# A change to a kernel

A Trainium2 kernel in Tile. Each change is traced through the code before it is run; then its result is given, and at the end why.

## The inputs

From the reference program:

~~~python
D_MODEL = 1024
BATCH = 1
SEQ = 2048
DEPTH = 1
N_HEADS = 16
HEAD_DIM = D_MODEL // N_HEADS
N_MIXERS = 2
CHUNK = 64
LEFT_CHUNKS = 8
BAND = (LEFT_CHUNKS + 1) * CHUNK
REL_CLIP = 128
N_REL = (CHUNK - 1) + REL_CLIP + 1
Q_BLOCK = 128
D_FF = int(math.ceil(D_MODEL * 8 / 3 / 256) * 256)
N_A_LAYERS = (DEPTH + N_MIXERS - 1) // N_MIXERS
RMS_EPS = 1e-6
kernel_name = "hybrid_chunkattn_stickbreak_trunk"
_drawn_inputs = setup_inputs
def setup_inputs(seed: int = 0) -> dict:
    key = jax.random.key(seed)
    ks = jax.random.split(key, 12)
    d, f = D_MODEL, D_FF
    nrm = lambda k, shape, fan: jax.random.normal(k, shape, jnp.float32) * (fan ** -0.5)
    gain = lambda k: 1.0 + 0.02 * jax.random.normal(k, (DEPTH, d), jnp.float32)
    return {
        "x": jax.random.normal(ks[0], (BATCH, SEQ, d), jnp.float32),
        "g_pre_mix": gain(ks[1]),
        "g_post_mix": gain(ks[2]),
        "w_qkv": nrm(ks[3], (DEPTH, d, 3 * d), d),
        "w_o": nrm(ks[4], (DEPTH, d, d), d),
        "rel_bias": 0.5 * jax.random.normal(ks[5], (N_A_LAYERS, N_HEADS, N_REL), jnp.float32),
        "g_pre_ffn": gain(ks[6]),
        "g_post_ffn": gain(ks[7]),
        "w_gate": nrm(ks[8], (DEPTH, d, f), d),
        "w_up": nrm(ks[9], (DEPTH, d, f), d),
        "w_down": nrm(ks[10], (DEPTH, f, d), f),
    }
def setup_inputs(seed=0):
    import zlib
    import numpy as np
    out = dict(_drawn_inputs(seed))
    spreads = {}
    factors = {'g_post_mix': 3.414, 'g_pre_ffn': 3.305, 'g_post_ffn': 4.957}
    for name, (base, spread) in spreads.items():
        noise = np.random.default_rng([zlib.crc32(name.encode()), seed]).standard_normal(out[name].shape)
        drawn = base * np.exp(spread * noise) if base else spread * noise
        out[name] = __import__('jax').numpy.asarray(drawn.astype(out[name].dtype))
    for name, factor in factors.items():
        out[name] = (out[name] * factor).astype(out[name].dtype)
    return out
~~~

## The kernel

This version passes the check below. Parts that the changes do not touch are left out, as marked.

~~~python
# ... lines 1 to 3 stand in the diff
from concourse import mybir
from concourse._compat import with_exitstack
from concourse.masks import make_identity
F32 = mybir.dt.float32
F32R = mybir.dt.float32r
AF = mybir.ActivationFunctionType
ALU = mybir.AluOpType
PSUM = bass.MemoryType.PSUM
DRAM = bass.MemoryType.DRAM
P = 128
D = 1024
SEQ = 2048
NH = 16
NPAIR = NH // 2
DFF = 2816
KT = D // P
HALF = 512
GROUP = 2 * HALF
NG = SEQ // GROUP
NF = DFF // P
# ... lines 24 to 26 left out
EPS = 1e-6
BIG = 1.0e38
C512 = 0.216
C256 = 0.110
QK_COST = 2 * KT * 3 * C512
V_COST = 4 * KT * 3 * C256
@with_exitstack
def trunk(
    ctx: ExitStack,
    tc: tile.TileContext,
    x: bass.AP,
    gains: bass.AP,
    w_a: bass.AP,
    w_o: bass.AP,
    rel_bias: bass.AP,
    w_gu: bass.AP,
    w_d: bass.AP,
    out: bass.AP,
):
    nc = tc.nc
    pe, act, dve, pool, sp = nc.tensor, nc.scalar, nc.vector, nc.gpsimd, nc.sync
    const = ctx.enter_context(tc.tile_pool(name="const", bufs=1))
    dram = ctx.enter_context(tc.tile_pool(name="dram", bufs=1, space=DRAM))
    wp = ctx.enter_context(tc.tile_pool(name="wp", bufs=2))
    hp = ctx.enter_context(tc.tile_pool(name="hp", bufs=2))
    xp = ctx.enter_context(tc.tile_pool(name="xp", bufs=2))
    ps = ctx.enter_context(tc.tile_pool(name="ps", bufs=2, space=PSUM))
    ident = const.tile([P, P], F32, name="ident")
    make_identity(nc, ident)
    neg_half = const.tile([P, 1], F32, name="neg_half")
    dve.memset(neg_half, -0.5)
    ones = const.tile([P, P], F32, name="ones")
    dve.memset(ones, 1.0)
    gt = const.tile([P, 4, KT], F32, name="gt")
    sp.dma_start(gt, gains)
    PRE_MIX, POST_MIX, PRE_FFN, POST_FFN = range(4)
    x1_d = [dram.tile([P, KT, HALF], F32, name=f"x1_{i}") for i in range(2 * NG)]
# ... lines 64 to 70 stand in the diff
        dve.memset(ext, 0.0)
        sp.dma_start(ext[:, 64 : 64 + N_REL], rel_bias)
        dve.tensor_copy(
            ext[:, 64 + N_REL :],
            ext[:, 63 + N_REL : 64 + N_REL].to_broadcast([NH, EXT - 64 - N_REL]),
        )
        sp.dma_start(ext_d, ext)
    plan = []
    for g in range(NG):
        plan += [w_a[n] for n in range(3 * NPAIR // 2)]
        plan += [w_o[c] for c in range(4)] * 2
    for g in range(NG):
        for c in range(NF // 2):
            plan += [w_gu[2 * c], w_gu[2 * c + 1], w_d[c]]
    ready = []
    def fetch():
        n = len(ready)
        if n == len(plan):
            return
        hi = wp.tile([P, 2048], F32R, tag="whi", name=f"whi_{n}")
        lo = wp.tile([P, 2048], F32R, tag="wlo", name=f"wlo_{n}")
        for c in range(2):
            s = slice(c * 1024, c * 1024 + 1024)
            raw = wp.tile([P, 1024], F32, tag="raw", name=f"raw_{n}_{c}", bufs=1)
            sp.dma_start(raw, plan[n][:, s])
            act.activation(hi[:, s], raw, AF.Copy)
            dve.tensor_tensor(lo[:, s], raw, hi[:, s].bitcast(F32), op=ALU.subtract)
        ready.append((hi, lo))
    taken = [0]
    def take(kk, ahead=True):
        n = taken[0]
        taken[0] += 1
        if len(ready) == n:
            fetch()
        if ahead:
            fetch()
        return tuple(w.rearrange("p (k c) -> p k c", k=kk) for w in ready[n])
    def products(pt, a_hi, a_lo, b_hi, b_lo, first, last):
# ... lines 109 to 188 stand in the diff
    ats = {}
    qs, ks, vs, bias = {}, {}, {}, {}
    def bias_tile(h):
        t = phase["ap"].tile([P, 640], F32, tag="bias", name=f"bias{h}", bufs=3)
        e = ext_d[h : h + 1, 0:1]
        sp.dma_start(t, bass.AP(tensor=e.tensor, offset=e.offset, ap=[[1, P], [1, 640]]))
        pool.memset(t[0:64, 0:64], -BIG)
        pool.memset(t[64:128, 576:640], -BIG)
        return t
    def v_job(g, s, j, whi, wlo):
        ap, ht = phase["ap"], hts[s]
        if s == 0 and g > 0:
            v = ap.tile([P, 4, 256], F32, tag="v", name=f"vh_{g}_{j}", bufs=5)
            sp.dma_start(v, vhist_d[g - 1][j])
            vs[g, -1, j] = v
        v = ap.tile([P, 4, 256], F32, tag="v", name=f"v_{g}_{s}_{j}", bufs=5)
        for t2 in range(2):
            pt = ps.tile([P, 2, 256], F32, tag="mm", name="pv_")
            for u in range(2):
                c = slice((2 * t2 + u) * P, (2 * t2 + u) * P + P)
                for k in range(KT):
                    products(
                        pt[:, u, :], ht[:, 0, k, c], ht[:, 1, k, c], whi[:, k, :], wlo[:, k, :],
                        k == 0, k == KT - 1,
                    )
                    yield 3 * C256
            act.activation(v[:, 2 * t2 : 2 * t2 + 2, :], pt, AF.Copy)
# ... lines 216 to 228 stand in the diff
            for k in range(KT):
                products(
# ... lines 231 to 260 stand in the diff
        def __init__(self, g, s, p):
            self.g, self.s, self.p = g, s, p
            self.prev = (g, s) != (0, 0)
            self.sc = {}
            self.pT = None
        def blocks(self, ib):
            if not self.prev:
                return [(r, r) for r in range(ib + 1)]
            return [(r, 4 - ib + r if r <= ib else r - 1 - ib) for r in range(5)]
        def scores(self, ib):
            g, s, p = self.g, self.s, self.p
            ap = phase["ap"]
            if (g, p, "bias") not in bias:
                bias[g, p, "bias"] = [bias_tile(2 * p + h) for h in range(2)]
            q, kk = qs[g, s, p], ks[g, p]
            low, cols = heads[0], slice(ib * P, ib * P + P)
            if self.prev:
                n, k0 = 640, s * HALF + ib * P
                cuts = [(P, 512, 768), (768, 1024, 1408)]
            else:
                n, k0 = (ib + 1) * P, HALF
                cuts = [(0, n), (512, 512 + n)]
            st = phase["psa"].tile([P, 3 * HALF], F32, tag="S", name="st", bufs=1)
            for h in range(2):
                c0 = cuts[h][0]
                for a, b in zip(cuts[h][:-1], cuts[h][1:]):
                    key = slice(k0 + a - c0, k0 + b - c0)
                    pe.matmul(st[:, a:b], q[:, h, cols], kk[:, h, key], start=True, stop=False)
                    pe.matmul(st[:, a:b], q[low, 2 + h, cols], kk[low, h, key], start=False, stop=True)
            for h in range(2):
                c0 = cuts[h][0]
                sc = scratch("sc")
                nmax = ap.tile([P, 1], F32, tag="nmax", name="nmax", bufs=4)
                rows = ap.tile([P, 2], F32, tag="rows", name="rows", bufs=4)
# ... lines 295 to 308 left out
        def transposed(self, ib, fill):
            if self.pT is None:
                t = xp.tile([P, 10 * HALF], F32, tag="big", name="pT", bufs=1)
                self.pT = t.rearrange("p (h r q) -> p h r q", h=2, r=5)
            cols = slice(ib * P, ib * P + P)
            sc = [self.sc.pop((ib, h)) for h in range(2)]
            blocks = self.blocks(ib)
            for h in range(2):
                part = blocks[:4]
                tt = phase["psa"].tile([P, 4, P], F32, tag="tt", name="tt", bufs=2)
                for u, (r, b) in enumerate(part):
                    pe.transpose(tt[:, u, :], sc[h][:, b * P : b * P + P], ident)
                dst = self.pT[:, h, 0 : len(part), cols]
                if h == 0:
                    dve.tensor_copy(dst, tt[:, : len(part), :])
                else:
                    act.activation(dst, tt[:, : len(part), :], AF.Copy)
            fill()
            if self.prev:
                r, b = blocks[4]
                tt = phase["psa"].tile([P, 4, P], F32, tag="tt", name="tt", bufs=2)
                for h in range(2):
                    pe.transpose(tt[:, h, :], sc[h][:, b * P : b * P + P], ident)
                dve.tensor_copy(self.pT[:, :, 4, cols], tt[:, 0:2, :])
        def output(self):
            g, s, p = self.g, self.s, self.p
            j = p // 2
            cur = vs[g, s, j]
            before = (vs[g, 0, j] if s else vs.get((g, -1, j))) if self.prev else None
            terms = [(0, cur, 0, 0, HALF)]
            for r in range(1, 5 if self.prev else 4):
                if self.prev:
                    terms.append((r, before, r - 1, 0, r * P))
                if r < 4:
                    terms.append((r, cur, r, r * P, HALF))
            po = phase["psa"].tile([P, HALF], F32, tag="po", name="po", bufs=1)
            for n, (r, v, kb, c0, c1) in enumerate(terms):
                for h in range(2):
                    c = (p % 2) * P + h * 64
                    pe.matmul(
                        po[heads[h], c0:c1], v[:, kb, c : c + 64], self.pT[:, h, r, c0:c1],
                        start=n == 0, stop=n == len(terms) - 1,
                    )
            if p < NPAIR - 1:
                ot = xp.tile([P, HALF], F32, tag="io", name="ot", bufs=3)
                dve.tensor_copy(ot, po)
                sp.dma_start(attn_d[2 * g + s][p], ot)
            else:
                at = ats[g, s]
                act.activation(at[:, 0, p, :], po, AF.Copy)
# ... lines 359 to 492 stand in the diff
                    said.add(("qk", g, s, p))
                if p % 2 == 0:
                    vw = take(KT)
                    for s in range(2):
# ... lines 497 to 577 stand in the diff
    ctx.enter_context(tc.manual_schedule(engines={mybir.EngineType.PE}))
    phase["ap"] = stack_a.enter_context(tc.tile_pool(name="ap", bufs=2))
    phase["psa"] = stack_a.enter_context(tc.tile_pool(name="psa", bufs=2, space=PSUM))
    work = dense()
    spent = [0.0]
    owed = [0.0]
    def fill(t):
        owed[0] += t
        while owed[0] > 0:
            c = next(work)
            if c is None:
                owed[0] = 0.0
# ... lines 590 to 603 stand in the diff
        for p in range(NPAIR):
            seq = []
            if p == 0:
                seq = [("qk", 1), ("v", 1)]
            else:
                seq = [("qk", 0), ("qk", 1)] + ([("v", 0), ("v", 1)] if p % 2 == 0 else [])
            for kind, s in seq:
                total += QK_COST if kind == "qk" else V_COST
                i = 2 * p + s
                due.append((4 * i - 1.4 if kind == "qk" else 4 * i + 4, total))
        slots = 8 * NPAIR
        for t in range(-1, slots):
            left = [(c - spent[0]) / max(d - t, 0.5) for d, c in due if c > spent[0]]
            rate = max(left + [3.8])
            if t + 1 < slots:
                job = jobs[(t + 1) // 4]
                until(("qk", g, job.s, job.p))
                job.scores((t + 1) % 4)
            fill(0.25 * rate)
            if t > 0 and t % 4 == 0:
                jobs[t // 4 - 1].output()
                i = t // 4 - 1
                fill(0.2 * rate)
# ... lines 627 to 641 stand in the diff
    import numpy as np
    a = {k: np.asarray(v) for k, v in inputs.items()}
    def rows(w):
        return np.transpose(w.reshape(-1, P, w.shape[1]), (1, 0, 2))
    wqkv, wo, wg, wu, wd = (rows(a[n][0]) for n in ("w_qkv", "w_o", "w_gate", "w_up", "w_down"))
    slabs = []
    for p in range(NPAIR):
        slabs.append(
            np.concatenate([wqkv[:, :, P * p : P * p + P], wqkv[:, :, D + P * p : D + P * p + P]], axis=2)
        )
        if p % 2 == 0:
            c = 2 * D + P * p
            slabs.append(wqkv[:, :, c : c + 256])
    gu = [
        np.concatenate([wg[:, :, P * f : P * f + P], wu[:, :, P * f : P * f + P]], axis=2) for f in range(NF)
    ]
    gains = np.stack([a[n][0] for n in ("g_pre_mix", "g_post_mix", "g_pre_ffn", "g_post_ffn")])
    return {
        "x": np.transpose(a["x"].reshape(SEQ // HALF, HALF, KT, P), (0, 3, 2, 1)),
        "gains": np.transpose(gains.reshape(4, KT, P), (2, 0, 1)),
# ... lines 662 to 665 left out
        "w_d": np.stack([wd[:, 2 * c : 2 * c + 2, :].reshape(P, 2048) for c in range(NF // 2)]),
    }
def kernel(**inputs):
    import numpy as np
    import concourse.bacc as bacc
    from concourse.bass_utils import run_bass_kernel_spmd
# ... lines 672 to 674 left out
    for name in _INS:
        v = np.ascontiguousarray(laid[name])
        arrays[f"in_{name}"] = v
        args.append(nc.dram_tensor(f"in_{name}", v.shape, mybir.dt.from_np(v.dtype), kind="ExternalInput").ap())
# ... lines 679 to 684 left out
~~~

## The check

Each version is built for the chip and then run in the instruction-level simulator with its race detector on. The run must end, and the outputs must be finite and agree with the reference within bounds. A version can fail by a data race, a semaphore race, a deadlock, NaN or inf, wrong values, a read of memory that it has not written, or a refusal by the build. The simulator fills memory that was never written with NaN and refuses most reads of bytes that still belong to an earlier tile. Tile gives a tile its slot at its first write; tiles of one tag take their slots in the order in which the code first writes them, while other ready work may be reordered; a deadlock over slots is found when the kernel is built.

## Change 1, to the kernel above

~~~diff
--- before.py
+++ after.py
@@ -1,3 +1,4 @@
+from collections import deque
 from contextlib import ExitStack
 import concourse.bass as bass
 import concourse.tile as tile
@@ -64,7 +65,7 @@
     attn_d = [[dram.tile([P, HALF], F32, name=f"attn_{p}_{i}") for p in range(NPAIR)] for i in range(2 * NG)]
     khist_d = [[dram.tile([P, 2, HALF], F32, name=f"kh_{p}_{g}") for p in range(NPAIR)] for g in range(NG - 1)]
     vhist_d = [[dram.tile([P, 4, 256], F32, name=f"vh_{j}_{g}") for j in range(NPAIR // 2)] for g in range(NG - 1)]
-    n_bounce = [0]
+    n_bounce, n_ht = [0], [0]
     ext_d = dram.tile([NH, EXT], F32, name="ext_d")
     with tc.tile_pool(name="extp", bufs=1) as extp:
         ext = extp.tile([NH, EXT], F32, name="ext")
@@ -109,80 +110,133 @@
         pe.matmul(pt, a_hi, b_hi, start=first, stop=False)
         pe.matmul(pt, a_hi, b_lo, start=False, stop=False)
         pe.matmul(pt, a_lo, b_hi, start=False, stop=last)
+    later = deque()
+    credit = [0.0]
+    def tick(w):
+        credit[0] += w
+        while later and credit[0] >= later[0][0]:
+            cost, step = later.popleft()
+            credit[0] -= cost
+            step()
+        if not later:
+            credit[0] = 0.0
+    def drain():
+        while later:
+            later.popleft()[1]()
+    def pause(w):
+        return [(w, lambda: None)]
     def scratch(name):
         return xp.tile([P, 640], F32, tag="sc", name=name, bufs=4)
-    def add_square(src, total, first, eng):
+    def add_square(src, total, first, eng, sq=None):
         if first:
             act.activation(total, src, AF.Square)
             return
-        sq = scratch("sq")[:, :HALF]
+        if sq is None:
+            sq = scratch("sq")[:, : src.shape[-1]]
         act.activation(sq, src, AF.Square)
         eng.tensor_tensor(total, total, sq, op=ALU.add)
-    def rstd_rows(total, dst, near=False):
-        pt = ps.tile([P, 4, P], F32, tag="mm", name="pssq")
-        for b in range(4):
-            pe.transpose(pt[:, b, :], total[:, b * P : b * P + P], ident)
-        m = const.tile([P, 4], F32, tag="ms", name="ms", bufs=2)
-        dve.reduce_sum(m, pt, axis=mybir.AxisListType.X)
-        dve.tensor_scalar(m, m, 1.0 / D, EPS, op0=ALU.mult, op1=ALU.add)
-        r = const.tile([P, 4], F32, tag="rs", name="rs", bufs=2)
-        pool.tensor_tensor(r, m, neg_half.to_broadcast([P, 4]), op=ALU.pow)
-        if near:
+    def rstd_steps(total, dst, near=False, keep=None, bank=None):
+        nb = total.shape[-1] // P
+        bank = bank or (lambda name: ps.tile([P, 4, P], F32, tag="mm", name=name))
+        r = {}
+        def by_token():
+            pt = bank("pssq")
+            for b in range(nb):
+                pe.transpose(pt[:, b, :], total[:, b * P : b * P + P], ident)
+            m = const.tile([P, 4], F32, tag="ms", name="ms", bufs=2)
+            dve.reduce_sum(m[:, :nb], pt[:, :nb, :], axis=mybir.AxisListType.X)
+            dve.tensor_scalar(m[:, :nb], m[:, :nb], 1.0 / D, EPS, op0=ALU.mult, op1=ALU.add)
+            r[0] = const.tile([P, 4], F32, tag="rs", name="rs", bufs=2) if keep is None else keep
+            pool.tensor_tensor(r[0][:, :nb], m[:, :nb], neg_half.to_broadcast([P, nb]), op=ALU.pow)
+            if near:
+                return
+            d = dram.tile([4, P], F32, name=f"rstd_{n_bounce[0]}")
+            n_bounce[0] += 1
+            sp.dma_start(d.rearrange("b t -> t b"), r[0])
+            e = d[0:1, 0:1]
+            sp.dma_start(dst, bass.AP(tensor=e.tensor, offset=e.offset, ap=[[0, P], [1, HALF]]))
+        def spread():
             diag = scratch("diag")[:, :HALF].rearrange("p (b t) -> p b t", b=4)
-            pt = ps.tile([P, 4, P], F32, tag="mm", name="prs")
-            for b in range(4):
-                dve.tensor_scalar(diag[:, b, :], ident, r[:, b : b + 1], 1.0, op0=ALU.mult, op1=ALU.mult)
+            pt = bank("prs")
+            for b in range(nb):
+                dve.tensor_scalar(diag[:, b, :], ident, r[0][:, b : b + 1], 1.0, op0=ALU.mult, op1=ALU.mult)
                 pe.matmul(pt[:, b, :], ones, diag[:, b, :], start=True, stop=True)
-            act.activation(dst, pt.rearrange("p b t -> p (b t)"), AF.Copy)
-            return
-        d = dram.tile([4, P], F32, name=f"rstd_{n_bounce[0]}")
-        n_bounce[0] += 1
-        sp.dma_start(d.rearrange("b t -> t b"), r)
-        e = d[0:1, 0:1]
-        sp.dma_start(dst, bass.AP(tensor=e.tensor, offset=e.offset, ap=[[0, P], [1, HALF]]))
+            act.activation(dst, pt[:, :nb, :].rearrange("p b t -> p (b t)"), AF.Copy)
+        return [(1.0, by_token)] + (pause(4.0) + [(1.0, spread)] if near else [])
     class Prep:
-        def __init__(self, src, gain):
-            self.src, self.gain = src, gain
-        def load(self, eng=None):
+        def __init__(self, s, src, gain):
+            self.s, self.src, self.gain = s, src, gain
+        def buffer(self):
             t = xp.tile([P, 10 * HALF], F32, tag="big", name="prep", bufs=1)
             self.t = t.rearrange("p (k c) -> p k c", k=10)
-            for k in range(KT):
-                sp.dma_start(self.t[:, k, :], self.src[:, k, :])
-                add_square(self.t[:, k, :], self.t[:, 8, :], k == 0, eng or pool)
+            self.total, self.r = self.t[:, 8, :], self.t[:, 9, :]
+        def load(self, eng=None, w=2.0):
+            def one(k):
+                def go():
+                    if k == 0:
+                        self.buffer()
+                    sp.dma_start(self.t[:, k, :], self.src[:, k, :])
+                    add_square(self.t[:, k, :], self.total, k == 0, eng or pool)
+                return w, go
+            return [one(k) for k in range(KT)]
+        def rstd(self, near=False, bank=None):
+            return [(0.0, lambda: later.extendleft(reversed(rstd_steps(self.total, self.r, near, bank=bank))))]
+        def load_only(self):
+            def one(k):
+                def go():
+                    if k == 0:
+                        t = self.r
+                        self.buffer()
+                        self.r = t
+                    sp.dma_start(self.t[:, k, :], self.src[:, k, :])
+                return 1.0, go
+            return [one(k) for k in range(KT)]
+        def norm(self):
+            def one(k):
+                def go():
+                    h = self.t[:, k, :]
+                    dve.scalar_tensor_tensor(
+                        h, h, gt[:, self.gain, k : k + 1], self.r, op0=ALU.mult, op1=ALU.mult
+                    )
+                return 1.0, go
+            return [one(k) for k in range(KT)]
+        def split(self, w=1.0):
+            def one(k):
+                def go():
+                    if k == 0:
+                        self.ht = ht_tile(self.s)
+                        hts[self.s] = self.ht
+                    h = self.t[:, k, :]
+                    act.activation(self.ht[:, 0, k, :], h, AF.Copy)
+                    dve.tensor_tensor(
+                        self.ht[:, 1, k, :], h, self.ht[:, 0, k, :].bitcast(F32), op=ALU.subtract
+                    )
+                return w, go
+            return [one(k) for k in range(KT)]
+    def ht_tile(s):
+        n_ht[0] += 1
+        return hp.tile([P, 2, KT, HALF], F32R, tag=f"ht{s}", name=f"ht_{n_ht[0]}", bufs=1)
+    class Post:
+        def __init__(self, y, total, gain, res, dst):
+            self.y, self.total, self.gain, self.res, self.dst = y, total, gain, res, dst
+        def square(self, dt, src, eng=None, sq=None):
+            add_square(src, self.total, dt == 0, eng or pool, sq)
         def rstd(self, near=False):
-            rstd_rows(self.t[:, 8, :], self.t[:, 9, :], near)
-        def norm(self):
-            for k in range(KT):
-                h = self.t[:, k, :]
-                dve.scalar_tensor_tensor(
-                    h, h, gt[:, self.gain, k : k + 1], self.t[:, 9, :], op0=ALU.mult, op1=ALU.mult
-                )
-        def split(self, name):
-            ht = hp.tile([P, 2, KT, HALF], F32R, tag="ht", name=name)
-            for k in range(KT):
-                h = self.t[:, k, :]
-                act.activation(ht[:, 0, k, :], h, AF.Copy)
-                dve.tensor_tensor(ht[:, 1, k, :], h, ht[:, 0, k, :].bitcast(F32), op=ALU.subtract)
-            return ht
-    class Post:
-        def __init__(self, y, nrm, gain, res, dst, first=0):
-            self.first = first
-            self.y, self.gain, self.res, self.dst = y, gain, res, dst
-            self.total = nrm
-        def square(self, dt, src, eng=None):
-            add_square(src, self.total, dt == 0, eng or pool)
-        def rstd(self, near=False):
-            rstd_rows(self.total, self.total, near)
-        def write(self, eng=None):
-            for dt in range(KT):
-                y = self.y[self.first + dt]
-                io = xp.tile([P, HALF], F32, tag="io", name="res", bufs=3)
-                sp.dma_start(io, self.res[:, dt, :])
-                dve.scalar_tensor_tensor(
-                    y, y, gt[:, self.gain, dt : dt + 1], self.total, op0=ALU.mult, op1=ALU.mult
-                )
-                (eng or pool).tensor_tensor(io, io, y, op=ALU.add)
-                sp.dma_start(self.dst[:, dt, :], io)
+            return rstd_steps(self.total, self.total, near)
+        def write(self, w=2.0, eng=None):
+            def one(dt):
+                def go():
+                    y = self.y[dt]
+                    n = y.shape[-1]
+                    io = xp.tile([P, HALF], F32, tag="io", name="res", bufs=3)[:, :n]
+                    sp.dma_start(io, self.res[:, dt, :])
+                    dve.scalar_tensor_tensor(
+                        y, y, gt[:, self.gain, dt : dt + 1], self.total, op0=ALU.mult, op1=ALU.mult
+                    )
+                    (eng or pool).tensor_tensor(io, io, y, op=ALU.add)
+                    sp.dma_start(self.dst[:, dt, :], io)
+                return w, go
+            return [one(dt) for dt in range(KT)]
     heads = (slice(0, 64), slice(64, 128))
     phase = {}
     hts = {}
@@ -216,13 +270,8 @@
         vs[g, s, j] = v
         if s == 1 and g + 1 < NG:
             sp.dma_start(vhist_d[g][j], v)
-    def qk_job(g, s, p, whi, wlo, start=None, middle=None, end=None):
-        if start:
-            start()
-        ap, ht = phase["ap"], hts[s]
-        q = ap.tile([P, 4, HALF], F32R, tag="q", name=f"q_{g}_{s}_{p}", bufs=2)
-        here = slice((s + 1) * HALF, (s + 2) * HALF)
-        a, b = heads
+    def qk_job(g, s, p, whi, wlo):
+        ht = hts[s]
         for which in range(2):
             pt = ps.tile([P, HALF], F32, tag="mm", name="pqk")
             c = slice(which * P, which * P + P)
@@ -231,30 +280,30 @@
                     pt, whi[:, k, c], wlo[:, k, c], ht[:, 0, k, :], ht[:, 1, k, :], k == 0, k == KT - 1
                 )
                 yield 3 * C512
-                if which == 0 and k == KT // 2 and middle:
-                    middle()
-            if which == 1 and end:
-                end()
             t = xp.tile([P, HALF], F32, tag="io", name="t", bufs=3)
             act.activation(t, pt, AF.Copy, scale=(0.125, 1.0)[which])
-            if which == 0:
-                for h, own in enumerate(heads):
-                    act.activation(q[a, h, :], t[own, :], AF.Copy)
-                    dve.tensor_tensor(q[a, 2 + h, :], t[own, :], q[a, h, :].bitcast(F32), op=ALU.subtract)
-                    pool.tensor_scalar(q[b, h, :], t[own, :], 1.0, 1.0, op0=ALU.mult, op1=ALU.mult)
-            else:
-                if s == 0:
-                    kk = ap.tile([P, 2, 3 * HALF], F32R, tag="k", name=f"k_{g}_{p}", bufs=2)
-                    ks[g, p] = kk
-                    if g > 0:
-                        sp.dma_start(kk[:, :, 0:HALF].bitcast(F32), khist_d[g - 1][p])
-                kk = ks[g, p]
-                for h, own in enumerate(heads):
-                    act.activation(kk[a, h, here], t[own, :], AF.Copy)
-                    dve.tensor_tensor(
-                        kk[b, h, here], t[own, :], kk[a, h, here].bitcast(F32), op=ALU.subtract
-                    )
-        qs[g, s, p] = q
+            keep_qk(g, s, p, which, t)
+    def keep_qk(g, s, p, which, t):
+        ap = phase["ap"]
+        a, b = heads
+        if which == 0:
+            q = ap.tile([P, 4, HALF], F32R, tag="q", name=f"q_{g}_{s}_{p}", bufs=2)
+            qs[g, s, p] = q
+            for h, own in enumerate(heads):
+                act.activation(q[a, h, :], t[own, :], AF.Copy)
+                dve.tensor_tensor(q[a, 2 + h, :], t[own, :], q[a, h, :].bitcast(F32), op=ALU.subtract)
+                pool.tensor_scalar(q[b, h, :], t[own, :], 1.0, 1.0, op0=ALU.mult, op1=ALU.mult)
+            return
+        here = slice((s + 1) * HALF, (s + 2) * HALF)
+        if s == 0:
+            kk = ap.tile([P, 2, 3 * HALF], F32R, tag="k", name=f"k_{g}_{p}", bufs=2)
+            ks[g, p] = kk
+            if g > 0:
+                sp.dma_start(kk[:, :, 0:HALF].bitcast(F32), khist_d[g - 1][p])
+        kk = ks[g, p]
+        for h, own in enumerate(heads):
+            act.activation(kk[a, h, here], t[own, :], AF.Copy)
+            dve.tensor_tensor(kk[b, h, here], t[own, :], kk[a, h, here].bitcast(F32), op=ALU.subtract)
         if s == 1 and g + 1 < NG:
             sp.dma_start(khist_d[g][p], kk[:, :, here].bitcast(F32))
     class Attend:
@@ -359,134 +408,191 @@
                 dve.tensor_tensor(at[:, 1, p, :], po, at[:, 0, p, :].bitcast(F32), op=ALU.subtract)
             said.add(("pv", g, s, p))
     def gather(g, s):
-        at = hp.tile([P, 2, KT, HALF], F32R, tag="ht", name=f"at_{g}_{s}")
+        at = ht_tile(s)
         for p in range(NPAIR - 1):
             a = xp.tile([P, HALF], F32, tag="io", name="al", bufs=3)
             sp.dma_start(a, attn_d[2 * g + s][p])
             act.activation(at[:, 0, p, :], a, AF.Copy)
             dve.tensor_tensor(at[:, 1, p, :], a, at[:, 0, p, :].bitcast(F32), op=ALU.subtract)
         ats[g, s] = at
-    def o_half(g, s, at_step):
+    def o_half(g, s, beside, at):
         while (g, s) not in ats:
             yield None
-        at = ats[g, s]
+        src = ats[g, s]
         ap = phase["ap"]
+        i = 2 * g + s
         tag, per, bufs = (("k", 6, 2), ("v", 2, 5))[s]
         y = []
         def more():
-            t = ap.tile([P, per * HALF], F32, tag=tag, name=f"y_{len(y)}", bufs=bufs)
+            t = ap.tile([P, per * HALF], F32, tag=tag, name=f"y_{i}_{len(y)}", bufs=bufs)
             y.extend(t.rearrange("p (k c) -> p k c", k=per)[:, n, :] for n in range(per))
-        more()
-        i = 2 * g + s
-        post = Post(y, y[0], POST_MIX, x[i], x1_d[i], 1)
+        def total():
+            if s == 0:
+                more()
+                return y.pop(0), y.pop(0)
+            return ap.tile([P, HALF], F32, tag="nrm", name=f"nrm_{i}", bufs=1), None
+        sums, sq = total()
+        post = Post(y, sums, POST_MIX, x[i], x1_d[i])
+        posts[g, s] = post
         for dt in range(KT):
             if dt % 2 == 0:
                 whi, wlo = take(KT)
-            if dt in at_step:
+            if dt == at:
                 while ("pv", g, 1, NPAIR - 1) not in said:
                     yield None
-                at_step[dt]()
+                later.extend(beside)
             pt = ps.tile([P, HALF], F32, tag="mm", name="py")
             c = slice((dt % 2) * P, (dt % 2) * P + P)
             for k in range(KT):
                 while k == KT - 1 and ("pv", g, s, NPAIR - 1) not in said:
                     yield None
                 products(
-                    pt, whi[:, k, c], wlo[:, k, c], at[:, 0, k, :], at[:, 1, k, :], k == 0, k == KT - 1
+                    pt, whi[:, k, c], wlo[:, k, c], src[:, 0, k, :], src[:, 1, k, :], k == 0, k == KT - 1
                 )
                 yield 3 * C512
-            if len(y) == dt + 1:
+            if len(y) == dt:
                 while s == 0 and ("pv", g, 1, NPAIR - 1) not in said:
                     yield None
                 more()
-            act.activation(y[dt + 1], pt, AF.Copy)
-            post.square(dt, pt)
-        posts[g, s] = post
-    def gate_up(f, s, whi, wlo, start=None, middle=None, end=None):
-        if start:
-            start()
-        pts = []
-        for which in range(2):
-            pt = ps.tile([P, HALF], F32, tag="mm", name="pgu")
-            c = slice(which * P, which * P + P)
-            for k in range(KT):
-                products(
-                    pt, whi[:, k, c], wlo[:, k, c], hts[s][:, 0, k, :], hts[s][:, 1, k, :],
-                    k == 0, k == KT - 1,
-                )
-                yield 3 * C512
-                if which == 0 and k == KT // 2 and middle:
-                    middle()
-            pts.append(pt)
-        if end:
-            end()
+            act.activation(y[dt], pt, AF.Copy)
+            post.square(dt, pt, sq=sq)
+    def gate_up_half(which, s, whi, wlo):
+        pt = ps.tile([P, HALF], F32, tag="mm", name="pgu")
+        c = slice(which * P, which * P + P)
+        for k in range(KT):
+            products(
+                pt, whi[:, k, c], wlo[:, k, c], hts[s][:, 0, k, :], hts[s][:, 1, k, :], k == 0, k == KT - 1
+            )
+            yield 3 * C512
+        return pt
+    def activate(f, s, gate, up):
         fp = phase["fp"]
         if f % 2 == 0 and s == 0:
             phase["a_hi"] = fp.tile([P, 2, GROUP], F32R, tag="ahi", name=f"ahi_{f}", bufs=2)
             phase["a_lo"] = fp.tile([P, 2, GROUP], F32R, tag="alo", name=f"alo_{f}", bufs=2)
         a_hi, a_lo = phase["a_hi"], phase["a_lo"]
         a = scratch("a")[:, :HALF]
-        act.activation(a, pts[0], AF.Silu)
-        dve.tensor_tensor(a, a, pts[1], op=ALU.mult)
+        act.activation(a, gate, AF.Silu)
+        dve.tensor_tensor(a, a, up, op=ALU.mult)
         cols = slice(s * HALF, s * HALF + HALF)
         act.activation(a_hi[:, f % 2, cols], a, AF.Copy)
         dve.tensor_tensor(a_lo[:, f % 2, cols], a, a_hi[:, f % 2, cols].bitcast(F32), op=ALU.subtract)
-    def down(c, whi, wlo, accs, posts=None, at_step=None):
+    def gate_up(f, s, whi, wlo):
+        gate = yield from gate_up_half(0, s, whi, wlo)
+        up = yield from gate_up_half(1, s, whi, wlo)
+        if f == 0 and s == 0:
+            drain()
+            if "fp" not in phase:
+                stack_a.close()
+                open_ffn()
+        activate(f, s, gate, up)
+    def down(c, whi, wlo, accs, cols, dts=range(KT), post=None, ahead=0):
         a_hi, a_lo = phase["a_hi"], phase["a_lo"]
-        for n in range(2 * KT):
-            s, dt = n // KT, n % KT
-            if at_step and n in at_step:
-                at_step[n]()
-            cols = slice(s * HALF, s * HALF + HALF)
+        n = cols.stop - cols.start
+        pts = {}
+        def part(dt, k):
+            if dt not in pts:
+                pts[dt] = phase["psf"].tile([P, HALF], F32, tag="pd", name="pd", bufs=6)[:, :n]
             d = slice(dt * P, dt * P + P)
-            pt = phase["psf"].tile([P, HALF], F32, tag="pd", name="pd", bufs=6)
-            for k in range(2):
-                products(
-                    pt, whi[:, k, d], wlo[:, k, d], a_hi[:, k, cols], a_lo[:, k, cols], k == 0, k == 1
-                )
-            yield 6 * C512
-            acc = accs[dt][:, cols]
+            products(
+                pts[dt], whi[:, k, d], wlo[:, k, d], a_hi[:, k, cols], a_lo[:, k, cols], k == 0, k == 1
+            )
+            return 3 * C512 * n / HALF
+        for dt in range(ahead):
+            yield part(dt, 0)
+        for dt in dts:
+            if dt >= ahead:
+                yield part(dt, 0)
+            yield part(dt, 1)
+            acc, pt = accs[dt][:, cols], pts.pop(dt)
             if c == 0:
                 dve.tensor_copy(acc, pt)
             else:
                 dve.tensor_tensor(acc, pt, acc, op=ALU.add)
-            if posts:
-                posts[s].square(dt, acc)
-    def run(*steps):
-        def go():
-            for f in steps:
-                f()
-        return go
+            if post:
+                post.square(dt, acc, dve if n < HALF else None)
+    def begin(whi, wlo, vhi, vlo):
+        ap = phase["ap"]
+        a, b = heads
+        u = ht_tile(0)
+        first = Prep(0, x[0], PRE_MIX)
+        first.buffer()
+        g_ = gt[:, PRE_MIX, :]
+        for k in range(KT):
+            h = first.t[:, k, :]
+            sp.dma_start(h, x[0][:, k, :])
+            act.activation(u[:, 0, k, :], h, AF.Copy, scale=g_[:, k : k + 1])
+            dve.scalar_tensor_tensor(
+                u[:, 1, k, :], h, g_[:, k : k + 1], u[:, 0, k, :].bitcast(F32), op0=ALU.mult, op1=ALU.subtract
+            )
+        for k in range(KT):
+            add_square(first.t[:, k, :], first.total, k == 0, dve)
+        rstd = ap.tile([P, HALF], F32, tag="nrm", name="rstd_0", bufs=1)
+        r = const.tile([P, 4], F32, name="rstd_col")
+        pts = []
+        for which in range(2):
+            pt = ps.tile([P, HALF], F32, tag="mm", name="pqk")
+            c = slice(which * P, which * P + P)
+            for k in range(KT):
+                products(pt, whi[:, k, c], wlo[:, k, c], u[:, 0, k, :], u[:, 1, k, :], k == 0, k == KT - 1)
+                yield 3 * C512
+            pts.append(pt)
+        def bank(name):
+            return phase["psa"].tile([P, 4, P], F32, tag="po", name=name, bufs=1)
+        later.extend(rstd_steps(first.total, rstd, keep=r, bank=bank))
+        second = Prep(1, x[1], PRE_MIX)
+        later.extend(second.load(dve, 0.6) + pause(3.0) + second.rstd(True, bank))
+        both = zip(second.norm(), second.split())
+        later.extend((0.3, step) for pair in both for _, step in pair)
+        v = ap.tile([P, 4, 256], F32, tag="v", name="v_0", bufs=5)
+        for t2 in range(2):
+            pt = phase["psa"].tile([P, 2, 256], F32, tag="tt", name="pv_", bufs=2)
+            for n in range(2):
+                c = slice((2 * t2 + n) * P, (2 * t2 + n) * P + P)
+                for k in range(KT):
+                    products(
+                        pt[:, n, :], u[:, 0, k, c], u[:, 1, k, c], vhi[:, k, :], vlo[:, k, :],
+                        k == 0, k == KT - 1,
+                    )
+                    yield 3 * C256
+            for n in range(2):
+                m = 2 * t2 + n
+                act.activation(v[:, m, :], pt[:, n, :], AF.Copy, scale=r[:, m : m + 1])
+        vs[0, 0, 0] = v
+        for which in range(2):
+            t = xp.tile([P, HALF], F32, tag="io", name="t", bufs=3)
+            dve.scalar_tensor_tensor(t, pts[which], (0.125, 1.0)[which], rstd, op0=ALU.mult, op1=ALU.mult)
+            keep_qk(0, 0, 0, which, t)
+        drain()
+        again = Prep(0, x[0], PRE_MIX)
+        again.r = rstd
+        later.extend(again.load_only() + again.norm() + again.split())
     def dense():
-        preps = [Prep(x[s], PRE_MIX) for s in range(2)]
-        preps[0].load(dve)
-        fetch()
-        preps[0].rstd(True)
-        preps[0].norm()
-        hts[0] = preps[0].split("h_0_0")
-        preps[1].load()
-        def split(n, name):
-            def go():
-                hts[n] = preps[n].split(name)
-            return go
+        halves = [slice(0, HALF), slice(HALF, GROUP)]
         for g in range(NG):
             for p in range(NPAIR):
                 qw = take(KT, ahead=p > 0)
                 if p == 0:
                     vw = take(KT, ahead=False)
                     if g == 0:
-                        steps = dict(end=run(preps[1].rstd, preps[1].norm, split(1, "h_0_1")))
+                        yield from begin(*qw, *vw)
                     else:
                         last = posts[g - 1, 1]
-                        steps = dict(start=split(1, f"h_{g}_1"), middle=last.rstd, end=last.write)
-                    yield from qk_job(g, 0, 0, *qw, **steps)
+                        sp1 = preps[1].split()
+                        later.extend(sp1[:4] + last.rstd() + sp1[4:] + pause(6.0) + last.write())
+                        yield from qk_job(g, 0, 0, *qw)
+                        drain()
+                        yield from v_job(g, 0, 0, *vw)
                     said.add(("qk", g, 0, 0))
-                    yield from v_job(g, 0, 0, *vw)
-                    said.add(("v", g))
+                    if g > 0:
+                        said.add(("start", g))
                     yield from qk_job(g, 1, 0, *qw)
                     said.add(("qk", g, 1, 0))
                     fetch()
                     yield from v_job(g, 1, 0, *vw)
+                    if g == 0:
+                        drain()
+                        said.add(("start", g))
                     continue
                 for s in range(2):
                     yield from qk_job(g, s, p, *qw)
@@ -497,81 +603,96 @@
                         yield from v_job(g, s, p // 2, *vw)
             n = 2 * (g + 1)
             preps = (
-                [Prep(x[n + s], PRE_MIX) for s in range(2)]
+                [Prep(s, x[n + s], PRE_MIX) for s in range(2)]
                 if g + 1 < NG
-                else [Prep(x1_d[s], PRE_FFN) for s in range(2)]
+                else [Prep(s, x1_d[s], PRE_FFN) for s in range(2)]
             )
-            yield from o_half(g, 0, {6: preps[0].load})
-            first = posts[g, 0]
+            yield from o_half(g, 0, preps[0].load() + pause(5.0) + preps[0].rstd(), 5)
+            drain()
+            first = posts[g, 0].write()
             yield from o_half(
                 g, 1,
-                {
-                    1: run(preps[0].rstd, first.rstd), 2: run(preps[0].norm, split(0, f"h_{g + 1}_0")),
-                    3: preps[1].load, 4: first.write, 6: preps[1].rstd, 7: preps[1].norm,
-                },
+                pause(6.0) + preps[0].norm() + posts[g, 0].rstd() + preps[0].split() + preps[1].load()
+                + first[:3] + preps[1].rstd() + first[3:] + preps[1].norm(),
+                0,
             )
+            drain()
         for g in range(NG):
             end = g == NG - 1
+            if g == 0:
+                post = posts[NG - 1, 1]
+                sp1 = preps[1].split()
+                later.extend(sp1[:4] + post.rstd() + sp1[4:] + pause(4.0) + post.write())
+            else:
+                pq = [posts["f", g - 1, s] for s in range(2)]
+                later.extend(pause(4.0) + pq[1].rstd() + pq[0].write() + pause(2.0) + pq[1].write())
             accs = None
             for c in range(NF // 2):
                 for f in (2 * c, 2 * c + 1):
                     if end and f == NF - 1:
                         break
                     w = take(KT)
-                    hooks = [{}, {}]
-                    if f == 0 and g == 0:
-                        post = posts[NG - 1, 1]
-                        hooks[0] = dict(
-                            start=split(1, "h2_0_1"), middle=post.rstd, end=run(post.write, close_attention)
-                        )
-                    elif f == 0:
-                        pq = [posts["f", g - 1, s] for s in range(2)]
-                        hooks[0] = dict(start=split(1, f"h2_{g}_1"), middle=pq[1].rstd, end=pq[0].write)
-                        hooks[1] = dict(end=pq[1].write)
-                    elif not end and f == NF - 4:
-                        preps = [Prep(x1_d[2 * (g + 1) + s], PRE_FFN) for s in range(2)]
-                        hooks[0] = dict(start=preps[0].load)
-                    elif not end and f == NF - 3:
-                        hooks[0] = dict(start=preps[0].rstd)
-                        hooks[1] = dict(start=preps[0].norm)
-                    elif not end and f == NF - 1:
-                        hooks[0] = dict(end=split(0, f"h2_{g + 1}_0"))
-                        hooks[1] = dict(middle=lambda: preps[1].load(dve))
-                    for s in range(2):
-                        yield from gate_up(f, s, *w, **hooks[s])
+                    if not end and f == NF - 4:
+                        preps = [Prep(s, x1_d[2 * (g + 1) + s], PRE_FFN) for s in range(2)]
+                        p0 = preps[0]
+                        later.extend(p0.load() + pause(6.0) + p0.rstd() + pause(12.0) + p0.norm())
+                    yield from gate_up(f, 0, *w)
+                    if not end and f == NF - 1:
+                        drain()
+                        later.extend(preps[0].split() + preps[1].load(dve, 1.0))
+                    yield from gate_up(f, 1, *w)
                 if accs is None:
                     accs = [
                         phase["fp"].tile([P, GROUP], F32, tag=f"acc{dt}", name=f"acc_{g}_{dt}", bufs=1)
                         for dt in range(KT)
                     ]
                 if c < NF // 2 - 1:
-                    yield from down(c, *take(2), accs)
+                    wd = take(2)
+                    for s in range(2):
+                        yield from down(c, *wd, accs, halves[s])
                     continue
-                mine = []
-                for s in range(2):
-                    nrm = phase["fp"].tile([P, HALF], F32, tag="nrm", name=f"nrm_{g}_{s}", bufs=2)
-                    cols = slice(s * HALF, s * HALF + HALF)
-                    mine.append(
-                        Post([t[:, cols] for t in accs], nrm, POST_FFN, x1_d[2 * g + s], out[2 * g + s])
+                def post_of(s, c0, n):
+                    nrm = phase["fp"].tile([P, HALF], F32, tag="nrm", name=f"nrm_{g}_{s}_{c0}", bufs=2)
+                    here = slice(c0, c0 + n)
+                    cols = slice(s * HALF + c0, s * HALF + c0 + n)
+                    i = 2 * g + s
+                    return Post(
+                        [t[:, cols] for t in accs], nrm[:, :n], POST_FFN, x1_d[i][:, :, here], out[i][:, :, here]
                     )
-                    posts["f", g, s] = mine[-1]
                 if not end:
-                    steps = {4: preps[1].rstd, 8: preps[1].norm, 12: mine[0].rstd}
-                    yield from down(c, *take(2), accs, mine, steps)
+                    wd = take(2)
+                    later.extend(pause(3.0) + preps[1].rstd() + pause(12.0) + preps[1].norm() + preps[1].split())
+                    for s in range(2):
+                        posts["f", g, s] = post_of(s, 0, HALF)
+                        if s == 0:
+                            yield from down(c, *wd, accs, halves[0], post=posts["f", g, 0])
+                        else:
+                            yield from down(c, *wd, accs, halves[1], range(2), posts["f", g, 1])
+                            for _, step in posts["f", g, 0].rstd():
+                                step()
+                            yield from down(c, *wd, accs, halves[1], range(2, KT), posts["f", g, 1])
+                    drain()
                     continue
+                f = NF - 1
                 w = take(KT)
                 wd = take(2)
                 yield from gate_up(f, 0, *w)
-                yield from gate_up(f, 1, *w)
-                yield from down(c, *wd, accs, mine, {10: mine[0].rstd, 11: mine[0].write})
-                mine[1].rstd(True)
-                mine[1].write(dve)
+                gate = yield from gate_up_half(0, 1, *w)
+                p0 = post_of(0, 0, HALF)
+                yield from down(c, *wd, accs, halves[0], post=p0)
+                later.extend(pause(4.0) + p0.rstd() + pause(6.0) + p0.write(1.0))
+                up = yield from gate_up_half(1, 1, *w)
+                activate(f, 1, gate, up)
+                p1 = post_of(1, 0, 256)
+                yield from down(c, *wd, accs, slice(HALF, HALF + 256), post=p1, ahead=6)
+                later.extend(pause(3.0) + p1.rstd(True) + p1.write(0.5))
+                p2 = post_of(1, 256, 256)
+                yield from down(c, *wd, accs, slice(HALF + 256, GROUP), post=p2)
+                later.extend(p2.rstd(True) + p2.write(0.0, dve))
+                drain()
     def open_ffn():
         phase["fp"] = stack_f.enter_context(tc.tile_pool(name="fp", bufs=2))
         phase["psf"] = stack_f.enter_context(tc.tile_pool(name="psf", bufs=2, space=PSUM))
-    def close_attention():
-        stack_a.close()
-        open_ffn()
     said = set()
     posts = {}
     stack_a, stack_f = ExitStack(), ExitStack()
@@ -590,14 +711,16 @@
                 return
             spent[0] += c
             owed[0] -= c
+            tick(c / (3 * C512))
     def until(key):
         while key not in said:
             c = next(work)
             assert c is not None, key
             spent[0] += c
             owed[0] -= c
+            tick(c / (3 * C512))
     for g in range(NG):
-        until(("v", g))
+        until(("start", g))
         spent[0] = owed[0] = 0.0
         jobs = [Attend(g, i % 2, i // 2) for i in range(2 * NPAIR)]
         due, total = [], 0.0
@@ -627,15 +750,16 @@
             else:
                 fill(0.2 * rate)
             if t >= 0:
-                jobs[t // 4].transposed(t % 4, lambda: fill(0.15 * rate))
-            fill(0.4 * rate)
+                jobs[t // 4].transposed(t % 4, lambda: fill(0.45 * rate))
+            fill(0.1 * rate)
             for s in range(2):
                 if (g, s) not in ats and ("qk", g, s, NPAIR - 1) in said and ("pv", g, s, NPAIR - 2) in said:
                     gather(g, s)
         fill(2.0)
         jobs[-1].output()
     for c in work:
-        pass
+        tick(c / (3 * C512))
+    drain()
     stack_f.close()
 _INS = ["x", "gains", "w_a", "w_o", "rel_bias", "w_gu", "w_d"]
 def _layout(inputs):
~~~

### Trace

1. Hunks in order.
 - Imports gain `deque`. `n_ht` is a name counter.
 - `later`, `credit`, `tick`, `drain` form a queue of deferred steps. `rstd_rows` becomes `rstd_steps` (tag "mm", or a given bank). `Prep` and `Post` return step lists. "ht" with two slots becomes "ht0" and "ht1" with one each.
 - `qk_job` loses its hooks; `keep_qk` writes q and k.
 - `o_half` takes `beside` and `at`; its sum lies in "k" (s=0) or a new ap tag "nrm" (s=1).
 - `gate_up` splits in two; `down` gets `cols`, `dts`, `ahead`; `begin` is new.
 - The last FFN group is cut into p0, p1, p2. The main loop ticks and waits on ("start", g).

2. Is every new name written before it is read? In `begin`, `hts[0]` is not set; u is used directly. `second.split` sets `hts[1]`, and `drain()` runs before `qk_job(0,1,0)` reads it. `again.split` sets `hts[0]` before the `drain()` that follows `v_job(0,1,0)`, and p=1 reads it only afterwards. `load_only` saves `self.r` across `buffer()`, so norm reads rstd_0, which the bounce DMA filled. Row 9 of the first buffer is neither written nor read. Closed.

3. Tag "big" has one slot. Could an old Prep be read after its successor is first written? In `begin`, the first sum is read in `by_token`, queued ahead of `second.load`; second finishes its split before again loads. In `o_half`, preps[0] loads at dt 5, after ("pv", g, 1, 7), so the last pT is done. Then `preps[0].split()` stands before `preps[1].load()`. The next pT waits for ("start", g), which follows a drain. Nothing crosses.

4. Tags ht0 and ht1. at_{g,0} needs the old hts[0] free; `gather` asks for ("qk", g, 0, 7), and the last v read is at p=6. `preps[0].split` runs beside `o_half(g,1)`, after every read of at_{g,0}. In the FFN, the split at f=NF-1 is queued after `gate_up(f, 0)`, and the ht1 split after `gate_up(f, 1)`. The replacement always follows the last reader.

5. PSUM banks. Attention has mm 2, S 3, tt 2, po 1, eight in all; the FFN has mm 2 and pd 6, eight. In `begin` both mm slots hold `pts` through V, so norm steps use `bank` (po) and V uses tt. po's two or three tiles follow each other in PE order and are read by DVE or ACT, which wait on nothing later. No third mm is asked for before `drain()` ends.

6. PE is in code order, so can a norm step find both mm slots held? At the start of the FFN: four splits cost 4 and the norm 1, so tick 5 of the first gate half. One slot is free. At f=NF-4: 16 + 6 + 1 = 23, tick 7 of the second gate half. In the last group, `later.extend(pause(4.0) + p0.rstd() ...` precedes the up half, so tick 5 fires with gate in one slot and up half accumulated in the other. That is a real suspicion: pssq is a third mm tile, and the remaining up matmuls stand behind its transposes.

7. What frees gate? `act.activation(a, gate, AF.Silu)` is gate's only reader and needs neither up nor pssq. ACT is not under the manual schedule, so the Silu, though traced later, is ready work and may go first. It needs a "sc" slot; the earlier sc tiles are p0's squares, which complete, and no sc tile is first written between the transposes and the Silu. Gate is freed, pssq gets the slot, and up continues. It costs a stall, without a cycle.

8. FFN "nrm" has two slots and the end uses three tiles. p0's steps cost 4+1+6+8 = 19 ticks. The up half gives 8, p1's down 16 half-ticks, 8 more: 16. p2's first Square comes after one further tick, so p0's last writes are traced after it. Does p2 wait for work that waits for p2? Those writes need io, `x1_d`, accs in columns 0 to 511 and p0's sum; DVE, Pool and SP are free to take them. They need no sc tile and no PE work. p2's accumulates into acc0 do not stand before p0's dt 6 and 7. p0 ends, the slot is released, p2's Square goes.

9. `down` with `ahead=6`: six pd tiles get their k=0 products, then dt 0 gets k=1 and is evacuated; dt 6 needs the slot of dt 0, already complete. Each tile has its own bank and `start` falls on k=0 only. a_hi row 1 for s=1 is traced by `activate` before p1's down.

10. y lists. For s=0 six slices less two leave four; `len(y) == dt` adds six at dt=4 after ("pv", g, 1, 7). For s=1, two per step at dt 0, 2, 4, 6. During attention the scores may hold all four sc slots; s=0 squares into its own `sq`, and s=1 reaches its squares only after all outputs. The attention-phase nrm serves rstd_0 and then nrm_1 and nrm_3, each read out before the next.

11. Generator values. `for c in work: tick(c / ...)` would break on None. After the last `jobs[-1].output()` every "pv" key is present and both gathers have run, so `o_half` yields no None.

12. Arithmetic of `begin`. u is x times gain, split hi and lo; r holds a token per partition and scales V by column m; rstd along the free axis scales q and k. The 0.125 is kept. The PSUM operand `pts[which]` is the only one from PSUM, so the PSUM page's limit of one such input holds. The per-partition scale of an ACTIVATE is a form that the ScalarE page allows.

13. Space in attention, bytes per partition: hp 65536; wp 36864; xp 20480+10240+6144 = 36864; ap 7680+20480+16384+24576+2048 = 71168; small tiles, padded to 32, about 1600. Total 212032 against about 208 KiB, by the SBUF page's size table. It fits by about 800. Lines 295 to 308 are left out and might hold a small tile; none is assumed.

14. DRAM. x1_d[2] and [3] are written before the FFN preps load them: the writes of `posts[1,1]` are drained in the first `gate_up`. p1 and p2 write disjoint columns of `out[3]`. Closing `stack_a` follows that drain.

15. Weighing. No certain fault was found. The riskiest access is pssq of p0 in the middle of the last up half, closed by `act.activation(a, gate, AF.Silu)`, which frees gate without up. If anything fails, a slot deadlock there or the narrow space would come first. The forecast is a pass.

Verdict before the run: it passes the check (chance of passing: 80 in 100).

### Result

The version passed the check.

## Why change 1 passed

A near version deadlocked:

~~~text
DeadlockException: Deadlock detected!
Tile prep_295 (needed by I-296, InstDMACopy from kernel.py::176) is waiting for a slot of tag 'big' of pool 'xp' (bufs=1); all of that tag's slots are held by prep_170.
Tile bias3_1198 (needed by I-1199, InstDMACopy from kernel.py::246) is waiting for a slot of tag 'bias' of pool 'ap' (bufs=3); all of that tag's slots are held by bias0_703, bias1_707, bias2_1194.
Tile pssq_277 (needed by I-278, InstMatmult from kernel.py::143) is waiting for a slot of tag 'mm' of pool 'ps' (bufs=2); all of that tag's slots are held by pqk_219, pqk_244.
[cut]
~~~

From that version to this one (the hunks that bear on the fault; 3 others are left out):

~~~diff
--- before.py
+++ after.py
@@ -128,16 +128,18 @@
     def scratch(name):
         return xp.tile([P, 640], F32, tag="sc", name=name, bufs=4)
-    def add_square(src, total, first, eng):
+    def add_square(src, total, first, eng, sq=None):
         if first:
             act.activation(total, src, AF.Square)
             return
-        sq = scratch("sq")[:, : src.shape[-1]]
+        if sq is None:
+            sq = scratch("sq")[:, : src.shape[-1]]
         act.activation(sq, src, AF.Square)
         eng.tensor_tensor(total, total, sq, op=ALU.add)
-    def rstd_steps(total, dst, near=False, keep=None):
+    def rstd_steps(total, dst, near=False, keep=None, bank=None):
         nb = total.shape[-1] // P
+        bank = bank or (lambda name: ps.tile([P, 4, P], F32, tag="mm", name=name))
         r = {}
         def by_token():
-            pt = ps.tile([P, 4, P], F32, tag="mm", name="pssq")
+            pt = bank("pssq")
             for b in range(nb):
                 pe.transpose(pt[:, b, :], total[:, b * P : b * P + P], ident)
@@ -156,5 +158,5 @@
         def spread():
             diag = scratch("diag")[:, :HALF].rearrange("p (b t) -> p b t", b=4)
-            pt = ps.tile([P, 4, P], F32, tag="mm", name="prs")
+            pt = bank("prs")
             for b in range(nb):
                 dve.tensor_scalar(diag[:, b, :], ident, r[0][:, b : b + 1], 1.0, op0=ALU.mult, op1=ALU.mult)
@@ -178,6 +180,6 @@
                 return w, go
             return [one(k) for k in range(KT)]
-        def rstd(self, near=False):
-            return [(0.0, lambda: later.extendleft(reversed(rstd_steps(self.total, self.r, near))))]
+        def rstd(self, near=False, bank=None):
+            return [(0.0, lambda: later.extendleft(reversed(rstd_steps(self.total, self.r, near, bank=bank))))]
         def load_only(self):
             def one(k):
@@ -535,7 +538,9 @@
                 yield 3 * C512
             pts.append(pt)
-        later.extend(rstd_steps(first.total, rstd, keep=r))
+        def bank(name):
+            return phase["psa"].tile([P, 4, P], F32, tag="po", name=name, bufs=1)
+        later.extend(rstd_steps(first.total, rstd, keep=r, bank=bank))
         second = Prep(1, x[1], PRE_MIX)
-        later.extend(second.load(dve, 0.6) + pause(3.0) + second.rstd(True))
+        later.extend(second.load(dve, 0.6) + pause(3.0) + second.rstd(True, bank))
         both = zip(second.norm(), second.split())
         later.extend((0.3, step) for pair in both for _, step in pair)
~~~

The place most likely to break is `begin`. It fills both "mm" slots with the q and k sums (`pts.append(pt)`). They are released only by `dve.scalar_tensor_tensor(t, pts[which], (0.125, 1.0)[which], rstd, ...)`, which needs `rstd`, and that needs the transposes into pssq.

In the near version pssq was itself an "mm" tile. The message shows that loop: pssq_277 waits for "mm", held by pqk_219 and pqk_244. The pqk tiles wait for rstd, and rstd waits for pssq. The prep_295 line follows from it: prep_170 is likely the first buffer, whose sum pssq must still read. The bias3_1198 line is likely downstream.

This version passes `bank` to both norms in `begin`, and `bank` takes tag "po" of `psa`. One pssq for the first half, then pssq and prs for the second, use that slot in turn. V uses "tt". No third "mm" tile is therefore asked for while both sums are held.

The deciding rule, that a tile waits at its first write until a slot of its tag is free, comes from the settled Tile behaviour and the message. The separate `sq` for `o_half` also differs. The printed part of the message names no "sc" tile, and the effect of `sq` alone was not run.

On a chip. No chip run of this version is shown, and a pass in the simulator leaves that open.

The trace in hindsight. Step 5 decided it: both "mm" slots are held by `pts`, and the norms go to po. Its "two or three" po tiles are three on recount: one pssq, then pssq and prs.

Step 13's sum recounts to 212032, with about 800 bytes spare. It rests partly on left-out lines; the build settles that the space suffices. Step 15 ranked the late pssq of p0 as riskiest. Step 7's closing of it, by the Silu that frees gate, agrees with the pass, as does step 8's three "nrm" tiles in two slots.

To carry over. When a change holds accumulated PSUM tiles until a normaliser is ready, list the tiles the normaliser itself first writes and check that their tag has a slot not held by those waiting sums.
